# A change to a kernel

A Trainium2 kernel in raw Bass. Each change is traced through the code before it is run; then its result is given, and at the end why.

## The inputs

From the reference program:

~~~python
D_MODEL = 1024
BATCH = 1
SEQ = 512
DEPTH = 2
GRID_W = 64
Q_BLOCK = 128
HEAD_DIM = 64
EPS = 1e-6
A_HEADS = 8
A_KV_HEADS = 2
A_GROUP = A_HEADS // A_KV_HEADS
A_WIDTH = A_HEADS * HEAD_DIM
A_KV_WIDTH = A_KV_HEADS * HEAD_DIM
ROPE_THETA = 10000.0
B_WIDTH = D_MODEL // 2
B_GROUPS = 8
CONV_WIDTH = 31
EVEN_IN = A_WIDTH + 2 * A_KV_WIDTH + 2 * B_WIDTH
EVEN_MIX = A_WIDTH + B_WIDTH
C_HEADS = 8
C_HEAD_DIM = D_MODEL // (2 * C_HEADS)
C_WIDTH = 2 * C_HEADS * C_HEAD_DIM
ODD_IN = 3 * C_WIDTH
REL_BUCKETS = 32
REL_MAX_DIST = 128
MOE_GROUPS = 4
MOE_PER_GROUP = 8
MOE_EXPERTS = MOE_GROUPS * MOE_PER_GROUP
MOE_TOPK = 2
MOE_HIDDEN = 512
MOE_BLOCK = 128
N_EVEN = (DEPTH + 1) // 2
N_ODD = DEPTH // 2
kernel_name = 'hybrid_gqa_conformer_diffattn_hmoe_encoder'
_drawn_inputs = setup_inputs
def setup_inputs(seed: int = 0) -> dict:
    key = jax.random.key(seed)
    ks = jax.random.split(key, 32)
    f32 = jnp.float32
    def nrm(k, shape, scale):
        return jax.random.normal(k, shape, f32) * scale
    def gain(k, shape):
        return 1.0 + 0.02 * jax.random.normal(k, shape, f32)
    D = D_MODEL
    return {
        'x': jax.random.normal(ks[0], (BATCH, SEQ, D), f32),
        'norm_mix': gain(ks[1], (DEPTH, D)),
        'norm_ffn': gain(ks[2], (DEPTH, D)),
        'norm_final': gain(ks[3], (D,)),
        'ev_w_in': nrm(ks[4], (N_EVEN, D, EVEN_IN), D ** -0.5),
        'ev_q_norm': gain(ks[5], (N_EVEN, HEAD_DIM)),
        'ev_k_norm': gain(ks[6], (N_EVEN, HEAD_DIM)),
        'ev_conv_w': nrm(ks[7], (N_EVEN, CONV_WIDTH, B_WIDTH), CONV_WIDTH ** -0.5),
        'ev_conv_b': nrm(ks[8], (N_EVEN, B_WIDTH), 0.02),
        'ev_gn_g': gain(ks[9], (N_EVEN, B_WIDTH)),
        'ev_gn_b': nrm(ks[10], (N_EVEN, B_WIDTH), 0.02),
        'ev_w_out': nrm(ks[11], (N_EVEN, EVEN_MIX, D), EVEN_MIX ** -0.5),
        'od_w_in': nrm(ks[12], (N_ODD, D, ODD_IN), D ** -0.5),
        'od_lam_q1': nrm(ks[13], (N_ODD, C_HEAD_DIM), 0.1),
        'od_lam_k1': nrm(ks[14], (N_ODD, C_HEAD_DIM), 0.1),
        'od_lam_q2': nrm(ks[15], (N_ODD, C_HEAD_DIM), 0.1),
        'od_lam_k2': nrm(ks[16], (N_ODD, C_HEAD_DIM), 0.1),
        'od_subln': gain(ks[17], (N_ODD, 2 * C_HEAD_DIM)),
        'od_w_out': nrm(ks[18], (N_ODD, C_WIDTH, D), C_WIDTH ** -0.5),
        'rel_bias': nrm(ks[19], (REL_BUCKETS, C_HEADS), 0.5),
        'moe_w_group': nrm(ks[20], (DEPTH, D, MOE_GROUPS), D ** -0.5),
        'moe_b_group': nrm(ks[21], (DEPTH, MOE_GROUPS), 0.01),
        'moe_w_expert': nrm(ks[22], (DEPTH, D, MOE_EXPERTS), D ** -0.5),
        'moe_b_expert': nrm(ks[23], (DEPTH, MOE_EXPERTS), 0.01),
        'moe_w1': nrm(ks[24], (DEPTH, MOE_EXPERTS, D, MOE_HIDDEN), D ** -0.5),
        'moe_w3': nrm(ks[25], (DEPTH, MOE_EXPERTS, D, MOE_HIDDEN), D ** -0.5),
        'moe_w2': nrm(ks[26], (DEPTH, MOE_EXPERTS, MOE_HIDDEN, D), MOE_HIDDEN ** -0.5),
    }
def setup_inputs(seed=0):
    import zlib
    import numpy as np
    out = dict(_drawn_inputs(seed))
    spreads = {}
    factors = {'norm_final': 9.07,
     'ev_q_norm': 5.047,
     'ev_k_norm': 4.614,
     'moe_b_group': 15.189,
     'od_subln': 3.725,
     'moe_b_expert': 2.721}
    for name, (base, spread) in spreads.items():
        noise = np.random.default_rng([zlib.crc32(name.encode()), seed]).standard_normal(out[name].shape)
        drawn = base * np.exp(spread * noise) if base else spread * noise
        out[name] = __import__('jax').numpy.asarray(drawn.astype(out[name].dtype))
    for name, factor in factors.items():
        out[name] = (out[name] * factor).astype(out[name].dtype)
    return out
~~~

## The kernel

This version passes the check below. Parts that the changes do not touch are left out, as marked.

~~~python
import math
P = 128
T, D = 512, 1024
TT, KD = T // P, D // P
DEPTH = 2
HD = 64
A_HEADS, A_KV = 8, 2
A_HEADS_PER_KV = A_HEADS // A_KV
CONV_W = 31
CONV_PE = 25
C_HEADS = 8
NG, NPG, NE = 4, 8, 32
# ... lines 13 to 17 left out
SLOT = 32
NQ = P // SLOT
DQ = D // NQ
NBLK = NE + 2 * T // SLOT
NTHR = T // SLOT - 1
PIECES = 10
# ... lines 24 to 28 left out
C_COLS = {}
# ... lines 30 to 44 left out
def build(nc, x, consts, params, bucket, norm_final, ev_w_in, ev_w_out, od_w_in, od_w_out, w1, w3, w2, out):
# ... lines 46 to 52 left out
    with ctx:
        base = (nc.sbuf_base + 127) // 128 * 128
        size_of = {F32: 4, F32R: 4, BF16: 2, I32: 4, U32: 4}
        class Region:
            def __init__(self, at, size):
                self.at, self.end = at, at + size
            def take(self, name, shape, dt=F32):
                n = size_of[dt]
                for s in shape[1:]:
                    n *= s
                n = (n + 31) // 32 * 32
                t = nc.alloc_sbuf_tensor_at(name, shape, dt, offset=self.at)
                self.at += n
                assert self.at <= self.end, name
                return t
        KB = 1024
        ctx.enter_context(nc.sbuf_tensor("arena", [P, (nc.sbuf_usable_end - base) // 4 - 64], F32))
# ... lines 70 to 74 left out
        tail_at = ring_at + 144 * KB
        tail_size = nc.sbuf_usable_end - tail_at
        X = keep.take("X", [P, TT, D])
        CT = keep.take("CT", [P, C_W])
# ... lines 79 to 82 left out
        negone = keep.take("negone", [P, 1])
        iotaT = CT[:, C_COLS["ropec"][0]:C_COLS["ropec"][0] + T]
# ... lines 85 to 90 left out
        rows = Region(rows_at, 16 * KB)
        HN = rows.take("HN", [P, TT, D])
        PT = Region(rows_at, 16 * KB).take("PT", [P, 2, TT, T])
        PT0 = Region(rows_at, 16 * KB).take("PT0", [P, 2, 2, TT, P])
        ropetmp = Region(rows_at, 16 * KB).take("ropetmp", [P, TT, 640])
        mw = Region(rows_at + 8 * KB, 8 * KB)
        xg = mw.take("xg", [P, 2, DQ])
        xs = mw.take("xs", [P, DQ])
        xT = mw.take("xT", [P, KD, SLOT])
        hh = mw.take("hh", [2 * SLOT, HH])
        sgate = mw.take("sgate", [P, HH])
        yhi, ylo = mw.take("yhi", [P, DQ], F32R), mw.take("ylo", [P, DQ], F32R)
# ... lines 103 to 108 stand in the diff
            at = ring_at + 16 * KB * k if k < PIECES - 1 else small_at
            WU.append(Region(at, 16 * KB).take(f"wu_{k}", [P, KD, FH]))
            WD.append(Region(at, 16 * KB).take(f"wd_{k}", [P, FK, D]))
        hTf = Region(rows_at, 16 * KB).take("hTf", [P, KD, T])
        gfin = Region(ring_at, 4 * KB).take("gfin", [P, D])
        m0 = Region(ring_at + 32 * KB, 112 * KB)
# ... lines 115 to 136 left out
        tl = Region(tail_at, tail_size)
        bkt = tl.take("bkt", [32, REL])
        line = tl.take("line", [8, REL])
        tl = Region(tail_at, tail_size)
        P0 = tl.take("P0", [P, 2, 2, T])
        taps = Region(tail_at, tail_size).take("taps", [P, 4, T])
        tl = Region(tail_at, tail_size)
# ... lines 144 to 146 left out
        tl = Region(tail_at, tail_size)
        junk = tl.take("junk", [P, 512])
        tl = Region(tail_at, tail_size)
        HNA = tl.take("HNA", [P, 2, D])
        tl = Region(rows_at, 8 * KB)
# ... lines 152 to 191 left out
        tg = keep2.take("tg", [P, NBLK + 4, 2])
        tgc = keep2.take("tgc", [P, 2])
        blkI = keep2.take("blkI", [1, NE + 1], I32)
        nbk = keep2.take("nbk", [NE, NTHR + 3])
        nbb = keep2.take("nbb", [NE, P], BF16)
        BB = ctx.enter_context(nc.psum_tensor("bank", [P, 8, 512], F32))
        B = [BB[:, i, :] for i in range(8)]
        hh_t = B[2][:, 0:2 * SLOT], B[1][:, HH:HH + 2 * SLOT]
        hn_dram = [nc.dram_tensor(f"hn_dram{l}", (T, D), F32, kind="Internal").ap() for l in range(DEPTH)]
        line_dram = nc.dram_tensor("line_dram", (8, REL), F32, kind="Internal").ap()
        def sem(name):
            return ctx.enter_context(nc.semaphore(name))
# ... lines 204 to 210 stand in the diff
        s_gdone = sem("s_gdone")
        s_gfree = [sem("s_gfree0"), sem("s_gfree1")]
        s_last = [sem("s_last0"), sem("s_last1")]
        s_tab, s_wd, s_convd = sem("s_tab"), sem("s_wd"), sem("s_convd")
        s_cev = sem("s_cev")
        s_zsq, s_zss, s_zrs, s_zn, s_r2, s_rope = (sem(n) for n in ("s_zsq", "s_zss", "s_zrs", "s_zn", "s_r2", "s_rope"))
        s_qktr, s_qT, s_kT = sem("s_qktr"), sem("s_qT"), sem("s_kT")
        s_gmom, s_gcen, s_gsq, s_grs, s_gnr, s_gy = (sem(n) for n in ("s_gmom", "s_gcen", "s_gsq", "s_grs", "s_gnr", "s_gy"))
        s_s = [sem("s_s0"), sem("s_s1")]
        s_mx = [None, sem("s_mx1")]
        s_nmx = [sem("s_nmx0")]
        s_exp = [sem("s_exp0"), sem("s_exp1")]
        s_rs = [sem("s_rs0"), sem("s_rs1")]
        s_pn = [sem("s_pn0"), sem("s_pn1")]
        s_tr = [sem("s_tr0"), sem("s_tr1")]
        s_pt = [sem("s_pt0"), sem("s_pt1")]
        s_o = [sem("s_o0"), sem("s_o1")]
        s_cathi = [sem("s_cathi0"), sem("s_cathi1")]
        s_cat = [sem("s_cat0"), sem("s_cat1")]
        s_ps2, s_s2, s_wb = sem("s_ps2"), sem("s_s2"), [sem("s_wb0"), sem("s_wb1")]
        s_osb, s_osq, s_ms, s_on = (sem(n) for n in ("s_osb", "s_osq", "s_ms", "s_on"))
        s_hfd, s_hfps = sem("s_hfd"), sem("s_hfps")
        s_rsq, s_rln = sem("s_rsq"), sem("s_rln")
        s_var, s_pw, s_bc = (sem(n) for n in ("s_var", "s_pw", "s_bc"))
        s_ct, s_par, s_var2, s_row1 = sem("s_ct"), sem("s_par"), sem("s_var2"), sem("s_row1")
        s_mix = [sem("s_mix0"), sem("s_mix1")]
        def sems2(name):
            return [sem(f"{name}_{l}") for l in range(DEPTH)]
        s_hnst, s_lgps, s_rt, s_gexp, s_cnt, s_nb, s_bst, s_sel, s_idx, s_tabs = (
            sem(n) for n in ("s_hnst", "s_lgps", "s_rt", "s_gexp", "s_cnt", "s_nb", "s_bst",
                             "s_sel", "s_idx", "s_tabs"))
        s_piece = [sem(f"s_piece_{k}") for k in range(PIECES)]
        def slot_of(e, j):
            return (3 * e + j) % PIECES
        def expert_at(place):
            return place % NG * NPG + place // NG
# ... lines 247 to 250 left out
        s_icol, s_xtr, s_xT, s_g1, s_sg, s_h, s_htr, s_hT, s_g2, s_yev, s_sel1 = (
            sems2(n) for n in ("s_icol", "s_xtr", "s_xT", "s_g1", "s_sg", "s_h", "s_htr", "s_hT", "s_g2", "s_yev", "s_sel1"))
        s_mv = sems2("s_mv")
        s_h2, s_hT2 = sems2("s_h2"), sems2("s_hT2")
        s_tgc, s_gate = sems2("s_tgc"), sem("s_gate")
        s_sum, s_sumd, s_add, s_ylo, s_xcp = sems2("s_sum"), sems2("s_sumd"), sems2("s_add"), sems2("s_ylo"), sems2("s_xcp")
        s_mo = sems2("s_mo")
        s_xg = [sems2("s_xg_even"), sems2("s_xg_odd")]
        s_out, s_cbf = sem("s_out"), sem("s_cbf")
# ... lines 260 to 269 left out
        def load_group(sp, G, halves=range(2)):
# ... lines 271 to 306 left out
        def dense(pe, G, hi, lo, after=None, chunk=None, first=0, base=0):
# ... lines 308 to 312 left out
            for k in range(KD):
                u = 8 * G + k
                pe.wait_ge(s_ulo, u + 1)
                if chunk and (k or not first):
                    pe.wait_ge(chunk, base + max(k + 1, first))
# ... lines 318 to 344 left out
        def _(sp):
            sp.dma_start(CT[:, 0:P], consts[:, 0:P]).then_inc(s_ct, 16)
            for t in range(TT):
                sp.dma_start(X[:, t, :], x[0, t * P:t * P + P, :]).then_inc(s_x[t], 16)
# ... lines 349 to 353 left out
            def load_piece(l, e, j):
                k = slot_of(e, j)
                src = slice(expert_at(e), expert_at(e) + 1)
                if j < 2:
                    sp.dma_start(WU[k][:, :, :], (w1, w3)[j][l, src].rearrange("e (p k) f -> p (e k) f", p=P)).then_inc(s_piece[k], 16)
                else:
                    sp.dma_start(WD[k][:, :, :].rearrange("p (c a) d -> p c (a d)", c=2),
                                 w2[l, src].rearrange("e (c p a) d -> p (e c) (a d)", c=2, a=2)).then_inc(s_piece[k], 16)
            def load_last_up(l):
                for half in range(2):
                    ks = slice(half * KD // 2, (half + 1) * KD // 2)
# ... lines 365 to 370 stand in the diff
            def load_w2(l, e):
                load_piece(l, e, 2)
            for l in range(DEPTH):
                if l == 0:
# ... lines 375 to 383 left out
                    sp.dma_start(iotaT, consts[:, C_W:C_W + T]).then_inc(s_bktfin, 16)
# ... lines 385 to 392 left out
                else:
                    tot = sp.snap(sp.value_load(blkI[0:1, NE:NE + 1], min_val=NE, max_val=NBLK))
                    sp.wait_ge(s_g2[0], tot)
# ... lines 396 to 427 left out
                load_piece(l, 3, 0)
                def blocks_through(e):
                    return sp.snap(sp.value_load(blkI[0:1, e + 1:e + 2], min_val=1, max_val=NBLK))
                def refill(e):
                    down = blocks_through(e - 4) if e > 3 else None
                    up = blocks_through(e - 3)
                    if e > 3:
                        sp.wait_ge(s_g2[l], down)
                        if e < NE - 1:
                            load_piece(l, e, 0)
# ... lines 438 to 446 stand in the diff
            sp.wait_ge(s_g2[1], tot)
            sp.dma_start(gfin[:, :], norm_final.rearrange("(a d) -> a d", a=1).broadcast_to([P, D])).then_inc(s_bktfin, 16)
            sp.wait_ge(s_out, 16 * TT)
        @block.tensor
        def _(pe):
            ident = cst("ident")
            pe.wait_ge(s_ct, 16)
            def rows_to_features(l, half, t):
                pe.wait_ge(s_mix[l], TT * half + t + 1)
                bank = norm_bank(l, half, t)
                for k in range(4):
                    last = pe.transpose(bank[:, k * P:k * P + P], X[:, t, (4 * half + k) * P:(4 * half + k + 1) * P], ident)
# ... lines 459 to 466 left out
            def early_logits(l):
# ... lines 468 to 470 left out
                for t in range(TT):
                    first = hooks.get(t + 4)
# ... lines 473 to 485 left out
            def mixer0():
# ... lines 487 to 577 left out
            def mixer1():
# ... lines 579 to 641 left out
            def router(l):
                for t in range(TT):
                    rows_to_features(l, 1, t)
                for t in range(TT):
                    last = logits(l, 1, t)
                last.then_inc(s_lgps, 1)
                pe.wait_ge(s_rt, 3 * l + 3)
                pe.wait_ge(s_cbf, 3)
                for t in range(TT):
                    for u in range(t + 1):
                        last = pe.matmul(B[2][:, t * NE:t * NE + NE], cbf[:, 0 if u == t else 1, :], Mb[:, u, :],
                                         start=u == 0, stop=u == t)
                last.then_inc(s_cnt, 1)
                for t in range(TT):
                    last = pe.matmul(B[3][0:NE, 0:1], Mb[:, t, :], cbf[:, 1, 0:1], start=t == 0, stop=t == TT - 1)
                last.then_inc(s_cnt, 1)
                pe.wait_ge(s_nb, l + 1)
                pe.matmul(B[4][:, 0:NE + 1], nbb[:, :], cbf[0:NE, 2, 0:NE + 1], start=True, stop=True).then_inc(s_cnt, 1)
                pe.wait_ge(s_sel, 3 * l + 1)
                for t in range(TT):
                    row = X[:, t, :].rearrange("t (p k) -> t k p", k=KD)
                    for q in range(NQ):
                        last = pe.matmul(B[7][q * SLOT:q * SLOT + SLOT, 0:DQ].rearrange("s (a p) -> s a p", a=2), sel0[:, t, :], row[:, 2 * q:2 * q + 2, :],
                                         start=t == 0, stop=t == TT - 1)
                last.then_inc(s_idx, 1)
                pe.wait_ge(s_sel, 3 * l + 2)
                for j in range(8):
                    for q in range(NQ):
                        last = pe.matmul(B[5][q * SLOT:q * SLOT + SLOT, 0:NBLK + 4], slott[:, j, :], blksel[:, j, :], start=j == 0, stop=j == 7)
                last.then_inc(s_idx, 1)
                pe.wait_ge(s_xcp[l], 3)
                for a in range(2):
                    last = pe.transpose(B[0][:, a * P:a * P + P], xs[:, a * P:a * P + P], ident)
                last.then_inc(s_xtr[l], 1)
                pe.wait_ge(s_sel, 3 * l + 3)
                for j in range(8):
                    for q in range(NQ):
                        last = pe.matmul(B[6][q * SLOT:q * SLOT + SLOT, 0:NBLK + 4], slotv[:, j, :], blksel[:, j, :], start=j == 0, stop=j == 7)
                last.then_inc(s_idx, 1)
            def experts(l):
                pe.wait_ge(s_tabs, l + 1)
                def row_transposes(parts):
# ... lines 684 to 696 stand in the diff
                    at = slice(e, e + 1) if isinstance(i, int) else bass.ds(pe.snap(UNROLL * i + e), 1)
                    return pe.snap(pe.value_load(blkI[0:1, at], min_val=0, max_val=NBLK))
                def expert(e, b0, b1, i=0, ahead=True):
                    static = isinstance(i, int)
                    b2 = None
                    def wait_piece(j):
                        piece, count = landed(l, e, j)
                        pe.wait_ge(piece, count if static else 16 * 3 * UNROLL // PIECES * i + count)
                    with pe.Fori(b0, b1) as b:
                        final = e == NE - 1
                        if not final:
# ... lines 708 to 721 left out
                        pe.wait_ge(s_sel1[l], b + 1)
                        token_sums(0, {0: (s_add[l], 8 * b + 1)})
                        token_sums(1)
                        for a in range(2):
                            pe.wait_ge(*((s_tabs, l + 1), (s_ct, 16))[a])
                            pe.wait_ge((s_h, s_h2)[a][l], b + 1)
                            pe.transpose(hh_t[a], hh[:, a * P:a * P + P], ident[0:2 * SLOT, 0:2 * SLOT]
                                         ).then_inc(s_htr[l], 1)
                            if a == 0:
# ... lines 731 to 738 stand in the diff
                                for q in range(NQ):
# ... lines 740 to 747 stand in the diff
                    for e in range(UNROLL):
                        bounds = expert(e, *bounds, i, e < UNROLL - 1)
                rest = NE // UNROLL * UNROLL
                bounds = block_start(rest), block_start(rest + 1)
                for e in range(rest, NE):
# ... lines 753 to 776 stand in the diff
            def mixer_input(i, l, hi, ks=range(KD)):
                for k in ks:
# ... lines 779 to 805 left out
            def mixer0():
# ... lines 807 to 818 left out
                act.wait_ge(s_lam, 2)
                act.activation(lamt[:, 2:4], lamt[:, 0:2], ACT.Exp).then_inc(s_lam, 1)
# ... lines 821 to 839 left out
                def queries(j, bank):
                    act.wait_ge(s_qktr, j + 2)
                    act.activation(qT0[:, j, :], bank[:, :], ACT.Copy, scale=-HD ** -0.5).then_inc(s_qT, 1)
# ... lines 843 to 880 left out
                for c in range(4):
                    act.wait_ge(s_gy, c + 1)
# ... lines 883 to 890 stand in the diff
                for G in range(7, 12):
                    if G == 7:
# ... lines 893 to 940 left out
            def router(l):
                for t in range(TT):
                    squares(l, 1, t)
                def norm_rows(t):
                    return HNA[:, t, :] if t < 2 else HN[:, t, :]
                def store_rows(t):
                    act.wait_ge(s_hn, HN_BASE[2 * l + 1] + t + 1)
                    act.dma_start(hn_dram[l][t * P:t * P + P, :], norm_rows(t)).then_inc(s_hnst, 16)
                act.wait_ge(s_rsq, 2 * TT * (l + 1))
                act.wait_ge(s_rstd, l + 1)
                for t in range(TT):
                    if t == 2:
                        act.wait_ge(s_lgps, l + 1)
                    act.activation(norm_rows(t).rearrange("q (k p) -> q k p", k=KD), X[:, t, :].rearrange("q (p k) -> q k p", k=KD),
                                   ACT.Copy, scale=stats[:, 8 + t:9 + t]).then_inc(s_hn, 1)
                    if t >= 1:
                        store_rows(t - 1)
                store_rows(TT - 1)
                act.wait_ge(s_rt, 3 * l + 1)
                act.activation(r4[:, 8:12, :].rearrange("p a b -> p (a b)"), gd[:, :, :].rearrange("p t g -> p (t g)"), ACT.Exp).then_inc(s_gexp, 1)
                act.wait_ge(s_rt, 3 * l + 2)
                act.activation(r4[:, 5, :], r4[:, 4, :], ACT.Exp).then_inc(s_gexp, 1)
                act.wait_ge(s_hnst, 16 * TT * (l + 1))
                act.wait_ge(s_idx, 3 * l + 1)
                act.activation(xs[:, :], B[7][:, 0:DQ], ACT.Copy).then_inc(s_xcp[l], 1)
                act.activation(yhi[:, :], CT[:, 0:DQ], ACT.Copy, scale=0.0).then_inc(s_yev[l], 1)
                act.activation(ylo[:, :], CT[:, 0:DQ], ACT.Copy, scale=0.0).then_inc(s_ylo[l], 1)
            def experts(l):
                act.wait_ge(s_bst, l + 1)
                tot = act.snap(act.value_load(blkI[0:1, NE:NE + 1], min_val=NE, max_val=NBLK))
                act.wait_ge(s_xg[1][l], 16)
                act.wait_ge(s_xtr[l], 1)
                act.activation(xs[:, :], xg[:, 1, :], ACT.Copy).then_inc(s_xcp[l], 1)
                with act.Fori(0, tot) as b:
                    act.wait_ge(s_g1[l], b + 1)
                    for a in range(2):
                        act.activation(sgate[2 * SLOT:P, a * P:a * P + P], B[1][0:2 * SLOT, 0:HH].rearrange("q (p a) -> q a p", a=2)[:, a, :], ACT.Silu
                                       ).then_inc(s_sg[l], 1)
                    for a in range(2):
                        act.wait_ge(s_htr[l], 2 * b + a + 1)
                        act.activation(hT[:, :, :].rearrange("p (c a) s -> p a c s", c=2)[:, a, :, :],
                                       hh_t[a].rearrange("p (c s) -> p c s", c=2), ACT.Copy).then_inc((s_hT, s_hT2)[a][l], 1)
                    act.wait_ge(s_g2[l], b + 1)
                    act.wait_ge(s_sumd[l], b + 1)
                    act.wait_ge(s_tgc[l], b + 1)
                    act.activation(yhi[:, :], B[3][:, 0:DQ], ACT.Copy, scale=tgc[:, 1:2]).then_inc(s_yev[l], 1)
                    act.wait_ge(s_xg[0][l], 16 * ((b + 2) >> 1))
# ... lines 988 to 998 stand in the diff
        @block.vector
        def _(dve):
            def add_epsilon(i, t):
                dve.wait_ge(s_sq, TT * i + t + 1)
                dve.tensor_scalar(stats[:, 4 + t:5 + t], stats[:, t:t + 1], 1e-6, None, ALU.add).then_inc(s_var2, 1)
            def normalise_tile(i, t):
                dve.wait_ge(s_row1, TT * i + t + 1)
                if i < 2:
                    dve.tensor_scalar(HN[:, t, :], X[:, t, :], stats[:, 8 + t:9 + t], None, ALU.mult).then_inc(s_hn, 1)
                else:
# ... lines 1009 to 1016 stand in the diff
                    normalise_tile(i, t)
            def mixer_input(i, l, hi, lo, ks=range(KD)):
# ... lines 1019 to 1058 left out
            def mixer0():
# ... lines 1060 to 1070 left out
                for j in range(2):
                    dve.tensor_tensor_reduce(out=(ssum, rsum)[j][:, :], in0=lp[:, 2 * j, :], in1=lp[:, 2 * j + 1, :], scale=1.0, scalar=0.0,
                                             op0=ALU.mult, op1=ALU.add, accum_out=lamt[:, j:j + 1]).then_inc(s_lam, 1)
                splits(1)
                dve.wait_ge(s_lam, 3)
                dve.tensor_tensor(lamt[:, 4:5], lamt[:, 3:4], lamt[:, 2:3], ALU.subtract).then_inc(s_lam, 1)
                dve.wait_ge(s_lam, 4)
                dve.tensor_scalar(lamt[:, 5:6], lamt[:, 4:5], -LAM_INIT, None, ALU.add).then_inc(s_lam, 1)
                dve.tensor_scalar(lamt[:, 7:8], par("subln"), 1.0 - LAM_INIT, None, ALU.mult).then_inc(s_lam, 1)
# ... lines 1080 to 1086 left out
                def head_squares():
                    dve.wait_ge(s_zsq, 1)
                    dve.tensor_reduce(ssq[:, :], ropetmp[:, :, :].rearrange("p t (h d) -> p (t h) d", d=HD), AX, ALU.add).then_inc(s_zss, 1)
# ... lines 1090 to 1092 left out
                    dve.tensor_tensor(z3, z3, bcast(ssq[:, :], HD), ALU.mult).then_inc(s_zn, 1)
                splits(3, then={1: head_squares, 2: head_scale})
                dve.wait_ge(s_gfree[0], 8)
# ... lines 1096 to 1102 stand in the diff
                        g = gc[:, j, t, :].unsqueeze(1).broadcast_to([P, n, HD])
                        dve.tensor_tensor(v, v, g, ALU.mult).then_inc(s_zn, 1)
                dve.wait_ge(s_zn, 9)
                dve.tensor_tensor(zqk[:, :, :], zqk[:, :, :], ropetmp[:, :, :], ALU.add).then_inc(s_rope, 1)
                dve.wait_ge(s_gfree[1], 8)
                dve.wait_ge(s_line_st, 16)
                for n, w in enumerate(range(CONV_PE, CONV_W)):
                    for j in range(4):
# ... lines 1111 to 1113 left out
                        else:
                            dve.wait_ge(s_convd, 4 * (n - 1) + j + 1)
                            dve.scalar_tensor_tensor(out=taps[:, j, :], in0=hpad[:, j, w:w + T], scalar=at, in1=taps[:, j, :],
                                                     op0=ALU.mult, op1=ALU.add).then_inc(s_convd, 1)
# ... lines 1118 to 1133 left out
                for n in range(N):
                    dve.wait_ge(s_s[0], n + 1)
                    dve.tensor_reduce(nmx[:, 2 * n:2 * n + 2], BB[:, 4 + 2 * (n % 2):6 + 2 * (n % 2), :], AX, ALU.min).then_inc(s_nmx[0], 1)
# ... lines 1137 to 1152 left out
            def mixer1():
# ... lines 1154 to 1161 left out
                def difference(m):
# ... lines 1163 to 1168 left out
                    if m % TT == TT - 1:
                        h = m // TT
                        first = ssum[:, 8 * h:8 * h + 8:2]
                        dve.scalar_tensor_tensor(out=epss[:, TT * h:TT * h + TT], in0=first, scalar=1e-5, in1=first,
                                                 op0=ALU.mult, op1=ALU.mult).then_inc(s_s2, 1)
                def head_variance(h):
# ... lines 1175 to 1177 left out
                    dve.tensor_tensor(ovar[:, cols], B[7][:, 0:TT], epss[:, cols], ALU.add).then_inc(s_var, 1)
# ... lines 1179 to 1219 left out
            def router(l):
# ... lines 1221 to 1224 left out
                    ins.then_inc(s_v, 1)
                def link(ins):
# ... lines 1227 to 1233 stand in the diff
                br = par("br")[:, l * NL:(l + 1) * NL]
                dve.wait_ge(s_rstd, l + 1)
                for t in range(TT):
                    (link if t == TT - 1 else count)(dve.scalar_tensor_tensor(out=lg[:, t, :], in0=B[first + t][:, 0:NL], scalar=stats[:, 8 + t:9 + t],
                                                                              in1=br, op0=ALU.mult, op1=ALU.add))
# ... lines 1239 to 1261 left out
                dve.tensor_tensor(Mb[:, :, :], OH[:, :, 0, :], OH[:, :, 1, :], ALU.add).then_inc(s_rt, 1)
# ... lines 1263 to 1269 left out
                dve.tensor_copy(nbb[:, :], nbk[:, NTHR + 2:NTHR + 3].broadcast_to([NE, P])).then_inc(s_nb, 1)
# ... lines 1271 to 1283 left out
                dve.tensor_tensor(sel0[:, :, :], sel8[:, :, 0, :], sel8[:, :, 1, :], ALU.add).then_inc(s_sel, 1)
# ... lines 1285 to 1287 left out
                dve.tensor_copy(blkI[:, :], B[4][0:1, 0:NE + 1]).then_inc(s_bst, 1)
# ... lines 1289 to 1299 left out
                dve.tensor_tensor(idxI[:, :], B[5][:, 0:NBLK + 4], cst("gath").broadcast_to([P, NBLK + 4]), ALU.add).then_inc(s_tabs, 1)
                dve.tensor_scalar(tg[:, :, 0], B[5][:, 0:NBLK + 4], 1.0 / NQ, float(T), ALU.mult, ALU.add).then_inc(s_gate, 1)
            def experts(l):
                gain = par("nffn")[:, l * KD:l * KD + KD].rearrange("p (q a) -> p a q", a=2).unsqueeze(3).broadcast_to([P, 2, NQ, SLOT])
                def rows():
                    dve.tensor_tensor(xT[:, :, :].rearrange("p (q a) s -> p a q s", a=2),
                                      B[0][:, 0:2 * P].rearrange("p (a q s) -> p a q s", a=2, s=SLOT), gain, ALU.mult).then_inc(s_xT[l], 1)
                def add_sums(half, signal, bank=4):
                    for q in range(NQ):
                        xq = X[:, 2 * half:2 * half + 2, q * DQ:q * DQ + DQ]
                        dve.tensor_tensor(xq, B[bank + q][:, :].rearrange("p (t c) -> p t c", t=2), xq, ALU.add).then_inc(signal, 1)
                dve.wait_ge(s_xtr[l], 1)
                rows()
                dve.wait_ge(s_idx, 3 * l + 3)
# ... lines 1314 to 1339 stand in the diff
                (mixer0, mixer1)[l]()
                router(l)
                experts(l)
                combine(l)
        @block.gpsimd
# ... lines 1345 to 1351 stand in the diff
                    pool.wait_ge(s_var2, n)
                    pool.tensor_tensor(stats[:, 8 + t:9 + t], stats[:, 4 + t:5 + t], neghalf[:, 0:1], ALU.pow).then_inc(s_row1, 1)
            pool.wait_ge(s_tab, 2)
# ... lines 1355 to 1358 left out
            for j, g in enumerate(("qn", "kn")):
                pool.tensor_tensor(gc[:, j, :, :], cst("ropec").rearrange("p (t d) -> p t d", t=TT),
                                   par(g).unsqueeze(1).broadcast_to([P, TT, HD]), ALU.mult).then_inc(s_tab, 1)
# ... lines 1362 to 1364 left out
                for o in range(2):
                    pool.tensor_tensor(ov[:, :, :, o, :], sv[:, :, :, o, :], gv[:, :, 1 - o, :].unsqueeze(1).broadcast_to([P, TT, 2, 16]),
                                       ALU.mult).then_inc(s_tab, 1)
            wr = par("wr").rearrange("p (k n) -> p k n", n=NL)
            pool.tensor_tensor(wr, wr, bcast(par("nffr"), NL), ALU.mult).then_inc(s_wd, 1)
            for j in range(4):
# ... lines 1371 to 1377 stand in the diff
                    dst = ropetmp[:, t, a * HD:(a + n) * HD].rearrange("p (h g two s) -> p h g two s", g=2, two=2, s=16)
                    tab = gs[:, j, t, :].rearrange("p (g two s) -> p g two s", two=2, s=16)
# ... lines 1380 to 1383 left out
            def experts(l):
                pool.wait_ge(s_rln, l + 1)
                pool.tensor_tensor(stats[:, 8:12], stats[:, 4:8], neghalf[:, :], ALU.pow).then_inc(s_rstd, 1)
                for odd in range(2):
                    pool.memset(icol[:, odd:odd + 1], 0).then_inc(s_icol[l], 1)
                pool.wait_ge(s_icol[l], 2)
                pool.wait_ge(s_bst, l + 1)
                tot = pool.snap(pool.value_load(blkI[0:1, NE:NE + 1], min_val=NE, max_val=NBLK))
                pool.wait_ge(s_hnst, 16 * TT * (l + 1))
                pool.wait_ge(s_tabs, l + 1)
                last_row = pool.to_reg(NQ * T - 1)
                def rows_of(column, odd):
                    pool.indirect_dma_start(out=xg[:, odd, :], out_offset=None, in_=hn_dram[l].rearrange("t (q c) -> (t q) c", q=NQ),
                                            in_offset=bass.IndirectOffsetOnAxis(ap=column, axis=0),
                                            bounds_check=last_row, oob_is_err=False).then_inc(s_xg[odd][l], 16)
                def gather(b, odd):
                    nxt = b + 1 if isinstance(b, int) else pool.snap(b + 1)
                    pool.wait_ge(s_xcp[l], nxt)
                    pool.tensor_copy(icol[:, odd:odd + 1], idxI[:, b:b + 1] if isinstance(b, int) else idxI[:, bass.ds(b, 1)]).then_inc(s_icol[l], 1)
                    pool.wait_ge(s_hnst, 16 * TT * (l + 1))
                    pool.wait_ge(s_icol[l], nxt)
                    rows_of(icol[:, odd:odd + 1], odd)
                def selection(b):
                    nxt = pool.snap(b + 1)
                    pool.wait_ge(s_sel1[l], nxt)
                    pool.wait_ge(s_ylo[l], nxt)
                    pool.tensor_copy(tgc[:, :], tg[:, bass.ds(b, 1), :].rearrange("p b j -> p (b j)")).then_inc(s_tgc[l], 1)
                    pool.wait_ge(s_bktfin, 32)
                    pool.wait_ge(s_tgc[l], nxt)
                    pool.wait_ge(s_sumd[l], nxt)
                    pool.tensor_scalar(Sm[:, :], iotaT, tgc[:, 0:1], None, ALU.is_equal).then_inc(s_sel1[l], 1)
                pool.wait_ge(s_xcp[l], 2)
                rows_of(idxI[:, 1:2], 1)
                pool.wait_ge(s_bktfin, 32)
                pool.wait_ge(s_gate, 2 * l + 2)
# ... lines 1419 to 1431 stand in the diff
            experts(0)
            row_rstd(2)
            pool.wait_ge(s_tab, 2)
            pool.wait_ge(s_lam, 5)
# ... lines 1436 to 1439 left out
            for m in range(C_HEADS * TT):
                pool.wait_ge(s_exp[1], 2 * m + 2)
                pool.tensor_tensor(rsum[:, 2 * m + 1:2 * m + 2], ssum[:, 2 * m + 1:2 * m + 2], negone[:, 0:1], ALU.pow).then_inc(s_rs[1], 1)
# ... lines 1443 to 1525 left out
~~~

## The check

Each version is built for the chip and then run in the instruction-level simulator with its race detector on. The run must end, and the outputs must be finite and agree with the reference within bounds. A version can fail by a data race, a semaphore race, a deadlock, NaN or inf, wrong values, a read of memory that it has not written, or a refusal by the build. The simulator fills memory that was never written with NaN and refuses most reads of bytes that still belong to an earlier tile. The race detector takes semaphore waits and drains, with what follows from them, as order. Queue order serves between TensorE's matmuls and transposes, except in the row-tile case below; on another engine it does not order a compute instruction's write after an earlier compute instruction's read, whatever the distance. It also counts as data races, when nothing orders them, two engines on one PSUM bank and 32-partition quadrant, reads included; two matmuls from different row tiles of one tiling mode into one bank and quadrant; and two Pool instructions in which different Q7 cores both read or both write the same 16 partitions, the cores being counted from each operand's start partition. A wait on an engine's compute instruction covers its earlier compute instructions. Most reads of SBUF or PSUM bytes last written under another tensor's name are refused, padding included.

## Change 1, to the kernel above

~~~diff
--- before.py
+++ after.py
@@ -103,6 +103,8 @@
         tl = Region(tail_at + 8 * KB, tail_size - 8 * KB)
         Sm = tl.take("Sm", [P, T], F32R)
         hT = tl.take("hT", [P, FK, SLOT])
+        SmL = Region(tail_at, 8 * KB).take("SmL", [P, T], F32R)
+        tgl = tl.take("tgl", [P, 1])
         ring = Region(ring_at, 144 * KB)
         WU, WD = [], []
         for k in range(PIECES):
@@ -204,7 +206,8 @@
         s_const, s_bktfin = sem("s_const"), sem("s_bktfin")
         s_x = [sem(f"s_x_{t}") for t in range(TT)]
         s_side, s_sidecp, s_line_st = sem("s_side"), sem("s_sidecp"), sem("s_line_st")
-        s_lam, s_negone = sem("s_lam"), sem("s_negone")
+        s_lam = sem("s_lam")
+        s_lastdown = sem("s_lastdown")
         s_sq, s_rstd, s_hn, s_htps, s_hi, s_lo = (sem(n) for n in ("s_sq", "s_rstd", "s_hn", "s_htps", "s_hi", "s_lo"))
         s_raw = [sem("s_raw0"), sem("s_raw1")]
         s_uhi, s_ulo, s_used = sem("s_uhi"), sem("s_ulo"), sem("s_used")
@@ -365,6 +368,12 @@
                     for j in range(2):
                         sp.dma_start(WU[slot_of(NE - 1, j)][:, ks, :], (w1, w3)[j][l, expert_at(NE - 1)].rearrange("(p k) f -> p k f", p=P)[:, ks, :]
                                      ).then_inc(s_last[half], 16)
+            def load_last_down(l):
+                k = slot_of(NE - 1, 2)
+                for a in range(2):
+                    sp.dma_start(WD[k][:, :, :].rearrange("p (c a) d -> p c a d", c=2)[:, :, a, :],
+                                 w2[l, expert_at(NE - 1)].rearrange("(c p a) d -> p c a d", c=2, a=2)[:, :, a, :]
+                                 ).then_inc((s_lastdown, s_piece[k])[a], 16)
             def load_w13(l, e, js=(0, 1)):
                 for j in js:
                     load_piece(l, e, j)
@@ -438,9 +447,10 @@
                     sp.wait_ge(s_g1[l], up)
                     if e < NE - 1:
                         load_piece(l, e, 1)
+                        load_piece(l, e, 2)
                     else:
                         load_last_up(l)
-                    load_piece(l, e, 2)
+                        load_last_down(l)
                 for e in range(3, NE):
                     refill(e)
             tot = sp.snap(sp.value_load(blkI[0:1, NE:NE + 1], min_val=NE, max_val=NBLK))
@@ -684,13 +694,13 @@
                     for a in parts:
                         last = pe.transpose(B[0][:, a * P:a * P + P], xs[:, a * P:a * P + P], ident)
                     return last
-                def token_sums(t, waits=(), bank=4):
+                def token_sums(t, waits=(), bank=4, sel=Sm, first=True, done=True):
                     for part in (yhi, ylo):
                         for q in range(NQ):
                             if part is yhi and q in waits:
                                 pe.wait_ge(*waits[q])
-                            last = pe.matmul(B[bank + q][:, t % 2 * DQ:t % 2 * DQ + DQ], Sm[q * SLOT:q * SLOT + SLOT, t * P:t * P + P],
-                                             part[q * SLOT:q * SLOT + SLOT, :], start=part is yhi, stop=part is ylo)
+                            last = pe.matmul(B[bank + q][:, t % 2 * DQ:t % 2 * DQ + DQ], sel[q * SLOT:q * SLOT + SLOT, t * P:t * P + P],
+                                             part[q * SLOT:q * SLOT + SLOT, :], start=first and part is yhi, stop=done and part is ylo)
                     if t % 2:
                         last.then_inc((s_sum, s_sumd)[t // 2][l], 1)
                 def block_start(e, i=0):
@@ -731,8 +741,13 @@
                                 pe.wait_ge(s_xcp[l], b + 4)
                             last = row_transposes((a,))
                         last.then_inc(s_xtr[l], 1)
-                        wait_piece(2)
+                        if final:
+                            pe.wait_ge(s_lastdown, 16 * (l + 1))
+                        else:
+                            wait_piece(2)
                         for a in range(2):
+                            if final and a:
+                                wait_piece(2)
                             pe.wait_ge((s_hT, s_hT2)[a][l], b + 1)
                             for c in range(2):
                                 k = 2 * c + a
@@ -740,8 +755,8 @@
                                     last = pe.matmul(B[3][q * SLOT:q * SLOT + SLOT, 0:DQ], hT[:, k, :], WD[slot_of(e, 2)][:, k, q * DQ:q * DQ + DQ],
                                                      start=a == 0 and c == 0, stop=a == 1 and c == 1)
                         last.then_inc(s_g2[l], 1)
-                        token_sums(2, {0: (s_add[l], 8 * b + 3), 2: (s_add[l], 8 * b + 5)})
-                        token_sums(3)
+                        token_sums(2, {0: (s_add[l], 8 * b + 3), 2: (s_add[l], 8 * b + 5)}, done=not final)
+                        token_sums(3, first=not final, done=not final)
                     return b1, b2
                 with pe.Fori(0, NE // UNROLL) as i:
                     bounds = block_start(0, i), block_start(1, i)
@@ -753,24 +768,24 @@
                     bounds = expert(e, *bounds, 0, e < NE - 1)
                 tot = pe.snap(pe.value_load(blkI[0:1, NE:NE + 1], min_val=NE, max_val=NBLK))
                 pe.wait_ge(s_ylo[l], tot + 1)
-                pe.wait_ge(s_sel1[l], tot + 1)
+                pe.wait_ge(s_tab, 2 * l + 11)
                 pe.wait_ge(s_xT[l], tot + 1)
-                pe.wait_ge(s_xcp[l], tot + 4)
-                pe.wait_ge(s_xg[0][l], 16 * (tot >> 1) + 16)
-                pe.wait_ge(s_xg[1][l], 16 * (tot >> 1) + 32)
-                token_sums(0, bank=0)
-                token_sums(1, bank=0)
-                token_sums(2, {0: (s_add[l], 8 * tot + 1)})
-                token_sums(3)
+                token_sums(0, bank=0, sel=SmL)
+                token_sums(1, bank=0, sel=SmL)
+                token_sums(2, sel=SmL, first=False, done=False)
+                token_sums(3, sel=SmL, first=False)
             for l in range(DEPTH):
                 (mixer0, mixer1)[l]()
                 router(l)
                 experts(l)
         @block.scalar
         def _(act):
-            def rms(i, ready):
+            def rms(i, ready, gathered=()):
                 for t in range(TT):
                     act.wait_ge(*ready(t))
+                    if t == TT // 2:
+                        for through in gathered:
+                            act.wait_ge(*through)
                     act.activation(HN[:, t, :], X[:, t, :], ACT.Square, scale=D ** -0.5, accum_out=stats[:, t:t + 1]).then_inc(s_sq, 1)
                 if i == 0:
                     act.wait_ge(s_par, 16)
@@ -883,8 +898,8 @@
                     act.activation(hi0[:, 4 + c, :], hpad[:, c, 0:T], ACT.Copy).then_inc(s_cathi[0], 1)
                 splits(4, ks=range(4, KD))
                 last_splits(0)
-            def mixer1():
-                rms(2, lambda t: (s_mo[0], NQ * (t // 2 + 1)))
+            def mixer1(gathered):
+                rms(2, lambda t: (s_mo[0], t + 1), gathered)
                 splits(6, ks=range(4))
                 mixer_input(2, 1, hi1)
                 splits(6, ks=range(4, KD))
@@ -988,11 +1003,14 @@
                     act.wait_ge(s_xg[1][l], 16 * ((b + 3) >> 1))
                     act.wait_ge(s_xtr[l], b + 2)
                     act.activation(xs[:, :], xg[:, bass.ds(act.snap(b & 1), 1), :].rearrange("p o c -> p (o c)"), ACT.Copy).then_inc(s_xcp[l], 1)
-            for l in range(DEPTH):
-                (mixer0, mixer1)[l]()
-                router(l)
-                experts(l)
-            rms(4, lambda t: (s_mo[1], NQ * (t // 2 + 1)))
+                return (s_xg[0][l], 16 * (tot >> 1) + 16), (s_xg[1][l], 16 * (tot >> 1) + 32)
+            mixer0()
+            router(0)
+            gathered = experts(0)
+            mixer1(gathered)
+            router(1)
+            gathered = experts(1)
+            rms(4, lambda t: (s_mo[1], t + 1), gathered)
             for t in range(TT):
                 act.wait_ge(s_hn, HN_BASE[4] + t + 1)
                 act.dma_start(out[0, t * P:t * P + P, :], HN[:, t, :]).then_inc(s_out, 16)
@@ -1009,8 +1027,9 @@
                     dve.wait_ge(s_bktfin, 48)
                     dve.scalar_tensor_tensor(out=HN[:, t, :], in0=X[:, t, :], scalar=stats[:, 8 + t:9 + t], in1=gfin[:, :],
                                              op0=ALU.mult, op1=ALU.mult).then_inc(s_hn, 1)
-            def normalise(i):
-                add_epsilon(i, 0)
+            def normalise(i, first=0):
+                if not first:
+                    add_epsilon(i, 0)
                 for t in range(TT):
                     if t < TT - 1:
                         add_epsilon(i, t + 1)
@@ -1096,7 +1115,7 @@
                 dve.wait_ge(s_tab, 1)
                 evacuate(3, lambda a, b: dve.tensor_tensor(hpad[:, a, 15:15 + T], b[:, :], sg0[:, a, :], ALU.mult))
                 dve.wait_ge(s_r2, 1)
-                dve.wait_ge(s_tab, 8)
+                dve.wait_ge(s_tab, 9)
                 for t in range(TT):
                     for j, (a, n) in enumerate(((0, A_HEADS), (A_HEADS, A_KV))):
                         v = rope_in[:, t, a:a + n, :]
@@ -1227,7 +1246,7 @@
                     step[0] += 1
                     ins.then_inc(s_v, 1)
                     dve.wait_ge(s_v, step[0])
-                for j, first in enumerate((s_add, s_xcp, s_xcp)):
+                for j, first in enumerate((s_add, s_xcp, s_xcp, s_sg)):
                     dve.memset(r4[:, 3, j:j + 1], 0.0).then_inc(first[l], 1)
                 dve.wait_ge(s_lgps, l + 1)
                 first = 4 - 4 * l
@@ -1314,26 +1333,36 @@
                 dve.tensor_copy(tg[:, :, 1], B[6][:, 0:NBLK + 4]).then_inc(s_gate, 1)
                 dve.wait_ge(s_bst, l + 1)
                 tot = dve.snap(dve.value_load(blkI[0:1, NE:NE + 1], min_val=NE, max_val=NBLK))
-                with dve.Fori(0, tot) as b:
+                def expert_block(n, last=False):
                     for a in range(2):
-                        dve.wait_ge(s_sg[l], 2 * b + a + 1)
+                        dve.wait_ge(s_sg[l], 2 * n + a)
                         dve.tensor_tensor(hh[:, a * P:a * P + P], B[1][2 * SLOT:P, 0:HH].rearrange("q (p a) -> q a p", a=2)[:, a, :],
                                           sgate[2 * SLOT:P, a * P:a * P + P], ALU.mult).then_inc((s_h, s_h2)[a][l], 1)
-                    dve.wait_ge(s_sum[l], b + 1)
+                    dve.wait_ge(s_sum[l], n)
                     add_sums(0, s_add[l])
-                    dve.wait_ge(s_xtr[l], b + 2)
+                    dve.wait_ge(s_xtr[l], n + 1)
                     rows()
-                    dve.wait_ge(s_yev[l], b + 2)
+                    dve.wait_ge(s_yev[l], n + 1)
                     dve.scalar_tensor_tensor(out=ylo[:, :], in0=B[3][:, 0:DQ], scalar=tgc[:, 1:2], in1=yhi[:, :].bitcast(F32),
                                              op0=ALU.mult, op1=ALU.subtract).then_inc(s_ylo[l], 1)
-                    dve.wait_ge(s_sumd[l], b + 1)
-                    add_sums(1, s_add[l])
+                    if not last:
+                        dve.wait_ge(s_sumd[l], n)
+                        add_sums(1, s_add[l])
+                def add_tile(t):
+                    xt = X[:, t, :].rearrange("p (q c) -> p q c", q=NQ)
+                    dve.tensor_tensor(xt, BB[:, 4 * (t // 2):4 * (t // 2) + 4, t % 2 * DQ:t % 2 * DQ + DQ], xt, ALU.add).then_inc(s_mo[l], 1)
+                with dve.Fori(0, tot - 1) as b:
+                    expert_block(b + 1)
+                expert_block(tot, True)
                 dve.wait_ge(s_sum[l], tot + 1)
-                add_sums(0, s_mo[l], bank=0)
+                for t in range(2):
+                    add_tile(t)
                 dve.wait_ge(s_sumd[l], tot + 1)
-                add_sums(1, s_mo[l])
+                add_tile(2)
+                add_epsilon(l + 1, 0)
+                add_tile(3)
             def combine(l):
-                normalise(l + 1)
+                normalise(l + 1, 1)
                 if l == 0:
                     splits(6, ks=range(4))
             for l in range(DEPTH):
@@ -1345,7 +1374,7 @@
         def _(pool):
             pool.memset(hpad[:, :, :], 0.0).then_inc(s_tab, 1)
             pool.memset(neghalf[:, :], -0.5).then_inc(s_tab, 1)
-            pool.memset(negone[:, :], -1.0).then_inc(s_negone, 1)
+            pool.memset(negone[:, :], -1.0).then_inc(s_tab, 1)
             def row_rstd(i):
                 for t in range(TT):
                     n = TT * (i // 2) + t + 1
@@ -1371,7 +1400,7 @@
                 pool.tensor_tensor(Wd[:, j, :, :], bcast(par("convw")[:, j * CONV_W:(j + 1) * CONV_W], 32),
                                    cst("dia32").unsqueeze(1).broadcast_to([P, CONV_W, 32]), ALU.mult).then_inc(s_wd, 1)
             pool.wait_ge(s_zn, 1)
-            pool.wait_ge(s_tab, 8)
+            pool.wait_ge(s_tab, 9)
             for t in range(TT):
                 for j, (a, n) in enumerate(((0, A_HEADS), (A_HEADS, A_KV))):
                     src = zqk[:, t, a * HD:(a + n) * HD].rearrange("p (h g two s) -> p h g two s", g=2, two=2, s=16)
@@ -1419,13 +1448,17 @@
                 pool.tensor_scalar(Sm[:, :], iotaT, neghalf[:, 0:1], None, ALU.is_equal).then_inc(s_sel1[l], 1)
                 gather(2, 0)
                 gather(3, 1)
+                final = pool.snap(tot - 1)
+                pool.tensor_copy(tgl[:, :], tg[:, bass.ds(final, 1), 0:1].rearrange("p b j -> p (b j)")).then_inc(s_tab, 1)
+                pool.wait_ge(s_tab, 2 * l + 10)
+                pool.tensor_scalar(SmL[:, :], iotaT, tgl[:, 0:1], None, ALU.is_equal).then_inc(s_tab, 1)
                 pairs = pool.snap(tot >> 1)
                 with pool.Fori(0, pairs) as i:
                     for odd in range(2):
                         selection(pool.snap(2 * i + odd))
                         gather(pool.snap(2 * i + odd + 4), odd)
                 selection(pool.snap(2 * pairs))
-            pool.wait_ge(s_negone, 1)
+            pool.wait_ge(s_tab, 3)
             for i in range(A_HEADS * TT):
                 pool.wait_ge(s_exp[0], i + 1)
                 pool.tensor_tensor(rsum[:, i:i + 1], ssum[:, i:i + 1], negone[:, 0:1], ALU.pow).then_inc(s_rs[0], 1)
~~~

### Trace

**Step 1. The diff, in order.**
- SmL is 2 KB at tail_at. tgl is 32 B after hT.
- s_negone goes, and s_lastdown comes.
- load_last_down splits the last expert's w2 into two DMAs, on s_lastdown and s_piece.
- refill: placement of the third load.
- token_sums gains sel, first and done.
- expert(): waits for the split weights. In the final expert, tiles 2 and 3 are left open.
- PE tail: the waits on s_sel1, s_xcp and s_xg go, and a wait on s_tab comes. Tiles 2 and 3 accumulate into banks 4-7.
- rms gets `gathered` waits at t == 2. The s_mo counts become t+1.
- normalise skips the first epsilon.
- s_tab 8 becomes 9.
- The router adds a memset that increments s_sg.
- The DVE loop has its last block peeled and uses add_tile.
- Pool: negone is counted on s_tab, and tgl and SmL are built.

**Step 2. s_tab.** The three memsets give 3, and the old total of 8 becomes 9, as both changed waits ask. For l=0, tgl gives 10 (wait 10) and SmL gives 11, where PE waits `2 * l + 11` = 11. For l=1 the values are 12 and 13. The early waits of 1 and 2 still name hpad and neghalf. Any further s_tab wait in the omitted lines cannot be judged.

**Step 3. SmL bytes.** Is HNA, also at tail_at, still in use? Pool has passed `s_hnst, 16 * TT * (l + 1)`, so the stores of HNA have landed. It has also passed `s_gate, 2 * l + 2`, which follows the router's last matmuls and DVE ops. iotaT is covered by `s_bktfin, 32`. The value is tg column tot-1, which the old selection(tot-1) used. A wait separates tgl from its use as a scalar. PE reads SmL only after s_tab.

**Step 4. PSUM accumulation.** Trip b sums block b-1. In trip tot-1, tile 2's yhi has start=True and clears each of banks 4-7 over all four quadrants. Tile 3 has start=False, finds the bits of columns 256:512 clear and overwrites, then ylo adds. The tail adds block tot-1 to both halves with every bit set. If the last expert has several blocks, its earlier trips still start at tile 2, and on DVE only block tot is called with last=True. Row tile q alone writes bank 4+q, so no two row tiles meet in a bank. This agrees with the Trainium skill's page on PSUM, where start clears bits over a bank × quadrants and not data.

**Step 5. Banks 0-3 in the tail.** B[0] is released by s_xT tot+1 and B[3] by s_ylo tot+1, which follows yev. B[1] and B[2] are released by s_h2, s_hT and s_hT2 inside the trip. add_tile(0) and add_tile(1) read banks 0-3 after s_sum tot+1. Tiles 2 and 3 read banks 4-7 after s_sumd tot+1. Bank q with columns t%2*256 matches X's q c layout.

**Step 6. DVE counts.** s_sg starts at 1 from the memset; n=1, a=0 waits for 2, which is ACT's first increment. For n=tot, a=1 the wait is 2tot+1, exactly the total. s_add is 8b+5 after the first half of trip b, as PE asks. The omitted second add of the last block has no later waiter. r4's column 3 exists, because r4[:, 5, :] pairs with TT=4 values.

**Step 7. Split weights.** k = 2c+a in the DMA views and in the matmul. a=0 reads follow s_lastdown 16(l+1), and a=1 reads follow wait_piece(2), whose count still rises by 16.

**Step 8. Deadlock?** add_epsilon(l+1, 0) sits before add_tile(3) and needs the Square of tile 0, which needs only s_mo 1. ACT's gathered waits need Pool gathers, which need s_xcp ≤ tot+4 and selections up to 2·pairs-1 with s_sumd ≤ tot. All of these are reached. The trailing selection(tot) for even tot needs s_sumd tot+1, which the tail gives.

**Step 9. The gathered totals.** Even gathers are blocks 2..2·pairs+2, which is pairs+1 of them, so 16·pairs+16. Odd gathers are 1..2·pairs+3, which is pairs+2, so 16·pairs+32. Both match. xg lies at rows_at+8 KB, which is where HN[:, 2, :] begins, so placing the DMA wait at t == 2 is right for the DMA writes.

**Step 10. The removed wait on s_xcp.** What orders ACT's own last xs copy before HN[:, 2, :]? That copy, `act.activation(xs[:, :], xg[:, bass.ds(...)...])`, reads xg (bytes 0-2 KB of mw) and writes xs (2-3 KB). HN[:, 2, :] covers 0-4 KB of mw. On ACT, queue order does not order a write after an earlier read, so a semaphore path is needed.

s_xcp is 4 before the loop and b+5 after trip b, so the last copy makes it tot+4. The old PE tail waited for exactly that, and its sums led through s_mo to ACT.

The paths now:
- PE's in-loop wait `s_xcp[l], b + 4` reaches only tot+3 at b=tot-1.
- s_yev tot+1 and s_ylo tot+1 come from work before that copy in ACT's trip, so the PE tail, s_sum, s_sumd and s_mo 3 do not cover it.
- add_epsilon's wait on s_sq would cover it, but it stands after add_tile(2). It therefore protects HN[:, 3, :] and not HN[:, 2, :].
- The gathered waits: the last gather is block 2·pairs+3, and it waits for s_xcp 2·pairs+4.

**Step 11. Parity by hand.** With tot=48, pairs=24, the last gather waits for 52 = tot+4, so ACT's s_xg wait covers the copy. With tot=49, pairs=24, the last gather waits for 52 = tot+3, which is trip 47's copy. Trip 48 reads xg slot 0 and raises s_xcp to 53, and nothing waits for 53. ACT then writes HN[:, 2, :] over xg[:, 0, :] and xs with only queue order between. That is an unordered write after read for odd tot, in either layer.

**Step 12. Lower HN rows.** HN[:, 0:2, :] share rows_at..+8 KB with tensors in omitted lines. If idxI lay there, Pool's last copy would, for even tot, also be unordered with tile 0's Square. Its placement is not printed, so nothing rests on this.

**Step 13. Forecast.** Arithmetic, PSUM bits, counts and weight halves hold. The exposed access is ACT's HN[:, 2, :] write in rms(2) or rms(4) against its last read of xg, ordered only when tot is even. tot depends on the routing of each layer, and both layers would have to be even to escape. A data race is the likeliest first failure; a pass needs even block totals.

Verdict before the run: it fails with a data race (chance of passing: 36 in 100).

### Result

The version failed with a data race.

~~~text
RaceCondition: Single-core race (core 0)
WRITE(HN_56) without proper synchronization with prior op READ(xg_60) which is Activation instruction #464, but this WRITE is only synchronized with Activation instructions through #463.
Prior Instruction I-8793 : ACT Activation out=[dt.float32@xs_61_set:[[256, 128], [1, 256]]] in=[dt.float32@xg_60_set:R[Activation_tmp_8791][[512, 128], [1, 256]], 0, 1, 0] func=ActivationFunctionType.Copy  update:S[s_xcp_0]++1
Current Instruction I-8811 : ACT Activation wait:S[s_xg_odd_0]>=R[Activation_tmp_8808] out=[dt.float32@HN_56_set+2048:[[4096, 128], [1, 1024]], dt.float32@stats_52_set+2:[[16, 128], [1, 1]]] in=[dt.float32@X_49_set+2048:[[4096, 128], [1, 1024]], 0, 0.03125, 0] func=ActivationFunctionType.Square  update:S[s_sq]++1
~~~

## Trying a fix

Steps 10 and 11 found this fault. In the message, #464 is the earlier Copy reading xg_60 and updating s_xcp_0; the Square writing HN_56 at offset 2048 (tile 2) is synchronized only through #463. Its s_xg_odd_0 wait lacks that copy. Waiting for s_xcp at tot + 4 covers either parity and layer.

~~~diff
--- before.py
+++ after.py
@@ -1004,5 +1004,5 @@
                     act.wait_ge(s_xtr[l], b + 2)
                     act.activation(xs[:, :], xg[:, bass.ds(act.snap(b & 1), 1), :].rearrange("p o c -> p (o c)"), ACT.Copy).then_inc(s_xcp[l], 1)
-                return (s_xg[0][l], 16 * (tot >> 1) + 16), (s_xg[1][l], 16 * (tot >> 1) + 32)
+                return (s_xcp[l], tot + 4), (s_xg[0][l], 16 * (tot >> 1) + 16), (s_xg[1][l], 16 * (tot >> 1) + 32)
             mixer0()
             router(0)
~~~

The count s_xcp is 4 before ACT's loop and gains one per trip, so tot + 4 is its exact total and names the last copy. ACT has already issued that copy, so the wait cannot block itself, and rms uses it for both layers. Tiles 0 and 1 of layer 0 already got past the detector. The remaining risk is a later fault that the first one hid, around the moved tail waits or in layer 1, or one more live register on ACT. Chance of passing: 80 in 100.

The patched version passed the check.

The pass confirms that the wait for `tot + 4` closes the reported fault and that no further fault shows in the simulator; the patched version was not run on a chip. The patch cures the fault with one order. It gives up only the overlap between ACT's last `xs` copy and the tile 2 Square; for an even total the gather wait implied that order already. Restoring PE's tail wait for the same count before its sums would order the write too, since the sums, `s_mo` and ACT's rms come after it.

## Why change 1 failed

The deciding rule comes from the check's description: outside TensorE, queue order does not order a compute instruction's write after an earlier compute instruction's read, whatever the distance. Before the change, `pe.wait_ge(s_xcp[l], tot + 4)` in PE's tail protected tile 2, because the sums, `s_mo` and ACT's rms all came after it.

What a chip would do was not run. The Trainium skill's page on PSUM calls ScalarE's queue strict FIFO, which alone does not show that this write is safe after the read.

The trace in hindsight. Steps 10 and 11 decided it and hold. The race showed in layer 0, and only an odd total leaves the last copy uncovered, so `tot` was very likely odd there. Layer 1's parity stays open. Step 12 rested on left-out lines and was rightly given no weight. The patched version keeps the rest of the change, so its pass supports steps 2 to 9 in the simulator.

To carry over. When a tail wait on an engine's last read of a buffer is replaced by waits on later DMAs into it, count which read the last DMA really waited for, at both parities of the block total. If the same engine then overwrites the buffer, look for a semaphore path from its own last read.
